# A change to a kernel

A Trainium2 kernel in Tile for eight cores. Each change is traced through the code before it is run; then its result is given, and at the end why.

## The inputs

From the reference program:

~~~python
D_MODEL = 1024
BATCH = 1
SEQ = 512
DEPTH = 1
CTX_LEN = 256
GRID_W = 64
W_R = 1280
H_R = 5
BW = W_R // H_R
LRU_C = 8.0
CONV_R = 4
CONV_R_LEFT = 2
W_G = 1024
H_G = 8
GC = W_G // H_G
CHUNK = 128
D_FF = 2816
N_MOD = 6
EPS = 1e-6
OFF_RX = 0
OFF_RG = OFF_RX + W_R
OFF_U = OFF_RG + W_R
OFF_V = OFF_U + W_G
OFF_GR = OFF_V + W_G
OFF_GG = OFF_GR + D_MODEL
N_IN = OFF_GG + D_MODEL
kernel_name = "hybrid_rglru_gmlp_convffn_diffusion_block"
_first_inputs = setup_float32
_narrow_inputs = setup_float32
~~~

The reference program's inputs, by name, type and shape, before any split over the cores:

~~~text
x: bfloat16 [1, 512, 1024]
c: bfloat16 [1, 1024]
ctx: bfloat16 [1, 256, 1024]
c_ctx: bfloat16 [1024]
w_mod: bfloat16 [1, 1024, 6144]
b_mod: bfloat16 [1, 6144]
g_norm1: bfloat16 [1, 1024]
w_in: bfloat16 [1, 1024, 6656]
conv_w: bfloat16 [1, 4, 1280]
conv_b: bfloat16 [1, 1280]
lru_lam: bfloat16 [1, 2, 1280]
lru_wa: bfloat16 [1, 2, 5, 256, 256]
lru_ba: bfloat16 [1, 2, 1280]
lru_wx: bfloat16 [1, 2, 5, 256, 256]
lru_bx: bfloat16 [1, 2, 1280]
g_v: bfloat16 [1, 1024]
w_s: bfloat16 [1, 8, 128, 128]
b_s: bfloat16 [1, 128, 8]
w_pr: bfloat16 [1, 1280, 1024]
w_pg: bfloat16 [1, 1024, 1024]
w_out: bfloat16 [1, 1024, 1024]
g_norm2: bfloat16 [1, 1024]
w_up: bfloat16 [1, 1024, 5632]
ffn_conv_w: bfloat16 [1, 3, 3, 2816]
ffn_conv_b: bfloat16 [1, 2816]
w_down: bfloat16 [1, 2816, 1024]
g_final: bfloat16 [1024]
~~~

## The kernel

This version passes the check below.

~~~python
from concourse import mybir
import concourse.bass as bass
from concourse.libnrt import PhysicalAddress, get_dma_mask_from_physical, logical_to_physical_core_id
from concourse.masks import make_identity
BF = mybir.dt.bfloat16
F32 = mybir.dt.float32
AF = mybir.ActivationFunctionType
OP = mybir.AluOpType
ET = mybir.EngineType
GROUP = [list(range(8))]
HEAD_SRC = [0, 2, 4, 5, 7]
EPS = 1e-6
NLE = "natural_log_exp_and_others"
UORD = (0, 2, 1, 3)
def input_shard_spec():
    return {}
def kernel(tc, ins, outs):
    nc = tc.nc
    out = outs[0]
    V, S, G, T, SY = nc.vector, nc.scalar, nc.gpsimd, nc.tensor, nc.sync
    def send(dst, src, name, **kw):
        with tc.collective(replica_groups=GROUP, shared_outs=[dst], sems=1) as cc:
            (recv,) = cc.sems
            n = cc.remote_dma_broadcast_einops(dst, src, remote_sem=recv, **kw)
            cc.wait_inc(recv, n, acquire=[dst])
    with (tc.sbuf_pool(name="sb", bufs=1) as sb, tc.psum_pool(name="ps", bufs=1) as ps,
          tc.manual_schedule(engines={ET.SP, ET.Activation, ET.PE, ET.DVE, ET.Pool})):
        def t(shape, dt, name, tag=None):
            return sb.tile(shape, dt, name=name, tag=tag or name)
        def bank(name):
            return ps.tile([128, 512], F32, name=name, tag="one", bufs=3)
        def bankb(name):
            return ps.tile([128, 1024], BF, name=name, tag="aux", bufs=1)
        def aux(name):
            return ps.tile([128, 512], F32, name=name, tag="aux", bufs=1)
        def big(name):
            return ps.tile([128, 1024], F32, name=name, tag="big", bufs=2)
        crow = t([16, 128], BF, "crow")
        rows = t([56, 128], BF, "rows")
        rows2 = t([17, 128], BF, "rows2")
        ident = t([128, 128], BF, "ident")
        r8 = lambda v: v.rearrange("(k p) -> k p", p=128)
        S.dma_start(out=crow[0:8, :], in_=r8(ins["c"][0]))
        S.dma_start(out=crow[8:16, :], in_=r8(ins["c_ctx"]))
        S.dma_start(out=rows[0:48, :], in_=r8(ins["b_mod"][0]))
        S.dma_start(out=rows[48:56, :], in_=r8(ins["g_norm1"][0]))
        S.preload_act_table_set(NLE)
        def index(eng):
            p = eng.snap(eng.partition_id(), min_val=0, max_val=7)
            h = nc.s_assert_within(eng.snap((p * 5) >> 3), 0, 4, skip_runtime_bounds_check_because="core index is below 8")
            return p, h
        pid, head = index(SY)
        make_identity(nc, ident[:])
        pidg, headg = index(G)
        lrow = t([11, 256], BF, "lrow")
        frow = t([10, 352], BF, "frow")
        bsrow = t([1, 128], BF, "bsrow")
        wsq = t([128, 128], BF, "wsq")
        hs_ = bass.ds(headg * 256, 256)
        G.dma_start(out=lrow[0:4, :], in_=ins["conv_w"][0][:, hs_])
        G.dma_start(out=lrow[4:5, :], in_=ins["conv_b"][0:1, hs_])
        G.dma_start(out=lrow[5:7, :], in_=ins["lru_lam"][0][:, hs_])
        G.dma_start(out=lrow[7:9, :], in_=ins["lru_ba"][0][:, hs_])
        G.dma_start(out=lrow[9:11, :], in_=ins["lru_bx"][0][:, hs_])
        wmA = t([128, 8, 256], BF, "wmA", "W4")
        wmB = t([128, 8, 512], BF, "wmB", "W8")
        xc = t([128, 6, 1024], BF, "xc", "X12")
        xo = t([64, 1024], BF, "xo")
        wr = t([128, 8, 1024], BF, "wr", "W16")
        wa = t([128, 2, 2, 256], BF, "wa")
        wx = t([128, 2, 2, 256], BF, "wx")
        wpr = t([128, 10, 1024], BF, "wpr", "W20")
        wpg = t([128, 8, 1024], BF, "wpg", "P16")
        wmod = ins["w_mod"][0].rearrange("(k p) n -> p k n", p=128)
        win = ins["w_in"][0].rearrange("(k p) n -> p k n", p=128)
        for k in range(0, 8, 4):
            SY.dma_start(out=wmA[:, k:k + 4, :], in_=wmod[:, k:k + 4, bass.ds(pid * 256, 256)])
        for i in range(4):
            SY.dma_start(out=xc[:, 2 + i, :], in_=ins["x"][0][i * 128:(i + 1) * 128, :])
        onesb = t([128, 128], BF, "onesb")
        V.memset(onesb[:], 1.0)
        epst = t([128, 1], F32, "epst")
        V.memset(epst[:], EPS)
        eps4 = t([128, 1], F32, "eps4")
        V.memset(eps4[:], 4 * EPS)
        qt = t([128, 1], F32, "qt")
        V.memset(qt[:], 0.25)
        pxp = [t([128, 776], BF, f"pxp{i}") for i in range(2)]
        for i in range(2):
            V.memset(pxp[i][:], 0.0)
        def warm(n, mov):
            p = bank("warm")
            for j in range(n):
                T.matmul(p[:], onesb[:], mov, start=(j == 0), stop=(j == n - 1))
        warm(4, pxp[0][:, 0:512])
        pc = bankb("pc")
        T.transpose(pc[:, 0:16], crow[:], ident[0:16, 0:16])
        e1 = t([128, 16], F32, "e1")
        S.activation(e1[:], pc[:, 0:16], AF.Exp, scale=-1.0)
        V.tensor_scalar(e1[:], e1[:], 1.0, None, OP.add)
        V.reciprocal(e1[:], e1[:])
        sc = t([128, 2, 8], BF, "sc")
        V.tensor_tensor(sc[:].rearrange("p a b -> p (a b)"), pc[:, 0:16], e1[:], OP.mult)
        def modcol(dst, w, blk, ncol):
            for k in range(8):
                T.matmul(dst, w[:, k, blk * 128:(blk + 1) * 128], sc[:, 0:ncol, k], start=(k == 0), stop=(k == 7))
        warm(4, pxp[0][:, 0:512])
        pm = bank("pm")
        for m in range(2):
            modcol(pm[:, 2 * m:2 * m + 2], wmA, m, 2)
        mA = t([128, 4], F32, "mA")
        V.tensor_copy(mA[:], pm[:, 0:4])
        V.tensor_copy(wr[:, 0, 0:1], mA[:, 0:1])
        gA = t([128, 16, 2], F32, "gA")
        send(gA[:].rearrange("p (r j) c -> p r (j c)", j=2), mA[:], "gA", repeat="R p f -> S p R f")
        prow = bankb("prow")
        T.transpose(prow[:, 0:56], rows[:], ident[0:56, 0:56])
        cols = t([128, 73], F32, "cols")
        lcol = t([128, 2, 12], F32, "lcol")
        warm(16, pxp[0][:, 0:512])
        G.dma_start(out=rows2[0:8, :], in_=r8(ins["g_norm2"][0]))
        G.dma_start(out=rows2[8:16, :], in_=r8(ins["g_final"]))
        G.dma_start(out=rows2[16:17, :], in_=ins["g_v"][0:1, bass.ds(pidg * 128, 128)])
        G.dma_start(out=frow[0:9, :], in_=ins["ffn_conv_w"][0].rearrange("a b c -> (a b) c")[:, bass.ds(pidg * 352, 352)])
        G.dma_start(out=frow[9:10, :], in_=ins["ffn_conv_b"][0:1, bass.ds(pidg * 352, 352)])
        G.dma_start(out=wsq[:], in_=ins["w_s"][0][bass.ds(pidg, 1)].rearrange("o a b -> (o a) b"))
        G.dma_start(out=bsrow[:], in_=ins["b_s"][0][:, bass.ds(pidg, 1)].rearrange("a o -> o a"), allow_slow_non_contiguous=True)
        gpad = [t([128, 10, 66], BF, f"gpad{i}") for i in range(3)]
        for i in range(3):
            G.memset(gpad[i][:], 0.0)
        for k in range(0, 8, 4):
            SY.dma_start(out=wr[:, k:k + 4, 0:256], in_=win[:, k:k + 4, bass.ds(head * 256, 256)])
        for i in range(2):
            SY.dma_start(out=xc[:, i, :], in_=ins["ctx"][0][i * 128:(i + 1) * 128, :])
        for k in range(0, 8, 4):
            SY.dma_start(out=wr[:, k:k + 4, 512:640], in_=win[:, k:k + 4, bass.ds(pid * 128 + 3584, 128)])
        for d in range(2):
            SY.dma_start(out=wa[:, d], in_=ins["lru_wa"][0][d, bass.ds(head, 1)].rearrange("o (k p) j -> p (o k) j", p=128))
            SY.dma_start(out=wx[:, d], in_=ins["lru_wx"][0][d, bass.ds(head, 1)].rearrange("o (k p) j -> p (o k) j", p=128))
        for k in range(0, 8, 4):
            SY.dma_start(out=wr[:, k:k + 4, 640:768], in_=win[:, k:k + 4, bass.ds(pid * 128 + 2560, 128)])
        SY.dma_start(out=xo[:], in_=ins["x"][0][bass.ds(pid * 64, 64), :])
        for k in range(0, 8, 4):
            SY.dma_start(out=wr[:, k:k + 4, 768:1024], in_=win[:, k:k + 4, bass.ds(pid * 256 + 4608, 256)])
        for k in range(0, 8, 4):
            SY.dma_start(out=wr[:, k:k + 4, 256:512], in_=win[:, k:k + 4, bass.ds(head * 256 + 1280, 256)])
        for k in range(0, 8, 2):
            SY.dma_start(out=wmB[:, k:k + 2, :], in_=wmod[:, k:k + 2, bass.ds(pid * 512 + 2048, 512)])
        for k in range(8):
            SY.dma_start(out=wpg[:, k, :], in_=ins["w_pg"][0][k * 128:(k + 1) * 128, :])
        for k in range(10):
            SY.dma_start(out=wpr[:, k, :], in_=ins["w_pr"][0][k * 128:(k + 1) * 128, :])
        ss = t([128, 6], F32, "ss")
        rs1 = t([128, 6], F32, "rs1")
        xs = t([128, 6, 1024], BF, "xs", "X16")
        def square(i, eng):
            if eng is S:
                S.activation(xs[:, i, :], xc[:, i, :], AF.Square, accum_out=ss[:, i:i + 1])
            else:
                V.scalar_tensor_tensor(xs[:, i, :], xc[:, i, :], 1.0, xc[:, i, :], OP.mult, OP.mult, accum_out=ss[:, i:i + 1])
        def rstd(s):
            S.activation(rs1[:, s], ss[:, s], AF.Ln, scale=1.0 / 1024, bias=epst[:])
            S.activation(rs1[:, s], rs1[:, s], AF.Exp, scale=-0.5)
        dg = t([128, 6, 128], BF, "dg")
        def scale(i):
            V.tensor_scalar(dg[:, i, :], ident[:], rs1[:, i:i + 1], None, OP.mult)
        square(2, S)
        square(3, V)
        V.tensor_copy(cols[:, 0:56], prow[:, 0:56])
        square(4, S)
        square(5, V)
        rstd(slice(2, 6))
        for i in range(2, 6):
            scale(i)
        s1 = t([128, 2, 8], F32, "s1")
        V.tensor_tensor(gA[:], gA[:], cols[:, 0:16].unsqueeze(2).to_broadcast([128, 16, 2]), OP.add)
        for c in range(2):
            V.scalar_tensor_tensor(s1[:, c, :], gA[:, 8:16, c], 1.0, cols[:, 48:56], OP.add, OP.mult)
        for i in range(2):
            T.transpose(prow[:, 64 + 12 * i:75 + 12 * i], lrow[:, i * 128:(i + 1) * 128], ident[0:11, 0:11])
        V.tensor_copy(lcol[:, :, 0:11], prow[:, 64:88].rearrange("p (a b) -> p a b", a=2)[:, :, 0:11])
        cdiag = t([128, 8, 128], BF, "cdiag")
        for j in range(4):
            for i in range(2):
                G.tensor_scalar(cdiag[:, 2 * j + i, :], ident[:], lcol[:, i, j:j + 1], None, OP.mult)
        hT = t([128, 8, 768], BF, "hT", "W12")
        ph = [bank(f"phx{k}") for k in range(3)] + [big("phx3"), big("phx5"), aux("phx7")]
        phx = [ph[0][:], ph[1][:], ph[2][:], ph[3][:, 0:512], ph[3][:, 512:1024], ph[4][:, 0:512], ph[4][:, 512:1024], ph[5][:]]
        for k in range(8):
            for i in range(4):
                T.matmul(phx[k][:, i * 128:(i + 1) * 128], xc[:, 2 + i, k * 128:(k + 1) * 128], dg[:, 2 + i, :], start=True, stop=True)
        def evac_x(k):
            dst = hT[:, k, 256:768]
            if k in (0, 2, 5, 7):
                S.activation(dst, phx[k], AF.Identity, scale=s1[:, 0, k:k + 1], bias=gA[:, k, 0:1])
            else:
                V.tensor_scalar(dst, phx[k], s1[:, 0, k:k + 1], gA[:, k, 0:1], OP.mult, OP.add)
        KO = (0, 1, 2, 3, 5, 4, 7, 6)
        for k in KO:
            evac_x(k)
        square(0, S)
        square(1, V)
        rstd(slice(0, 2))
        scale(0)
        scale(1)
        sp = t([128, 2, 2], F32, "sp")
        ab = t([128, 2, 2], F32, "ab")
        S.activation(ab[:], lcol[:, :, 5:7], AF.Abs)
        S.activation(ab[:], ab[:], AF.Exp, scale=-1.0)
        S.activation(ab[:], ab[:], AF.Ln, bias=1.0)
        V.tensor_scalar(sp[:], lcol[:, :, 5:7], -1.0, 0.0, OP.mult, OP.max)
        V.tensor_tensor(sp[:], sp[:], ab[:], OP.add)
        V.tensor_scalar(sp[:], sp[:], -4.0, None, OP.mult)
        hb = t([128, 2, 4], F32, "hb")
        V.tensor_scalar(hb[:], lcol[:, :, 7:11], 0.5, None, OP.mult)
        prx = [bank(f"prx{i}") for i in range(2)]
        for n, k in enumerate(KO):
            for i in range(2):
                T.matmul(prx[i][:], wr[:, k, i * 128:(i + 1) * 128], hT[:, k, 256:768], start=(n == 0), stop=(n == 7))
        phc = [big(f"phc{j}") for j in range(2)]
        for k in range(8):
            for i in range(2):
                T.matmul(phc[k // 4][:, k % 4 * 256 + i * 128:k % 4 * 256 + i * 128 + 128], xc[:, i, k * 128:(k + 1) * 128], dg[:, i, :], start=True, stop=True)
        S.copy(pxp[0][:, 261:773], prx[0][:])
        V.tensor_copy(pxp[1][:, 261:773], prx[1][:])
        for k in (0, 4, 1, 5, 2, 6, 3, 7):
            dst, src = hT[:, k, 0:256], phc[k // 4][:, k % 4 * 256:k % 4 * 256 + 256]
            if k < 4:
                S.activation(dst, src, AF.Identity, scale=s1[:, 1, k:k + 1], bias=gA[:, k, 1:2])
            else:
                V.tensor_scalar(dst, src, s1[:, 1, k:k + 1], gA[:, k, 1:2], OP.mult, OP.add)
        xr = [t([128, 1024], BF, f"xr{i}") for i in range(2)]
        pcx = []
        for i in range(2):
            p = bank(f"pcx{i}")
            for j in range(4):
                T.matmul(p[:], cdiag[:, 2 * j + i, :], pxp[i][:, 259 + j:771 + j], start=(j == 0), stop=(j == 3))
            pcx.append(p)
        prc = [big(f"prc{i}") for i in range(2)]
        for i in range(2):
            for k in range(8):
                T.matmul(prc[i][:, 0:256], wr[:, k, i * 128:(i + 1) * 128], hT[:, k, 0:256], start=(k == 0), stop=(k == 7))
        S.activation(xr[0][:, 256:768], pcx[0][:], AF.Identity, bias=lcol[:, 0, 4:5])
        V.tensor_scalar(xr[1][:, 256:768], pcx[1][:], lcol[:, 1, 4:5], None, OP.add)
        pv = bank("pv")
        def vmm(n):
            for k in range(8):
                T.matmul(pv[:, n * 128:(n + 1) * 128], hT[:, k, 256 + n * 128:384 + n * 128], wr[:, k, 512:640], start=(k == 0), stop=(k == 7))
        S.copy(pxp[0][:, 2:258], prc[0][:, 0:256])
        V.tensor_copy(pxp[1][:, 2:258], prc[1][:, 0:256])
        S.preload_act_table_set("exp_and_others")
        pcc = [big(f"pcc{i}") for i in range(2)]
        for i in range(2):
            for j in range(4):
                T.matmul(pcc[i][:, 0:256], cdiag[:, 2 * j + i, :], pxp[i][:, j:j + 256], start=(j == 0), stop=(j == 3))
        for i in range(2):
            V.tensor_scalar(xr[i][:, 0:256], pcc[i][:, 0:256], lcol[:, i, 4:5], None, OP.add)
        for i in range(2):
            V.tensor_copy(xr[i][:, 768:1024], xr[i][:, 0:256])
        vq = t([128, 512], F32, "vq", "yl")
        vt = t([128, 512], F32, "vt", "rgel")
        vg = t([128, 4, 128], BF, "vg")
        vgf = vg[:].rearrange("p a b -> p (a b)")
        def vgelu2():
            V.scalar_tensor_tensor(vgf, vt[:], 1.0, pv[:], OP.add, OP.mult)
        vss = t([128, 4], F32, "vss")
        vsq = t([128, 4, 128], BF, "vsq", "sq")
        vssg = t([128, 8, 4], F32, "vssg")
        aall = t([128, 4, 768], F32, "aall", "A12")
        gi, a2, a2p = {}, {}, {}
        fcol = t([128, 3, 10], F32, "fcol")
        fdiag = t([128, 9, 128], BF, "fdiag")
        gfd = t([128, 8, 128], BF, "gfd")
        def xmm(p, o):
            for k in range(8):
                T.matmul(p, wr[:, k, o:o + 128], hT[:, k, 256:768], start=(k == 0), stop=(k == 7))
        mt = {}
        def gates_pe(u):
            d, i = u // 2, u % 2
            pp = {}
            for nm, w in (("r", wa), ("i", wx)):
                pp[nm] = p = big("pg" + nm)
                for (o, a, n) in (((512, 256, 512),) if d == 0 else ((0, 256, 512),)):
                    for k in range(2):
                        T.matmul(p[:, o:o + n], w[:, d, k, i * 128:(i + 1) * 128], xr[k][:, a:a + n], start=(k == 0), stop=(k == 1))
            for nm, w in (("r", wa), ("i", wx)):
                for (o, a, n) in (((256, 0, 256),) if d == 0 else ((512, 768, 256),)):
                    for k in range(2):
                        T.matmul(pp[nm][:, o:o + n], w[:, d, k, i * 128:(i + 1) * 128], xr[k][:, a:a + n], start=(k == 0), stop=(k == 1))
            return pp
        def gates(u, pp):
            d, i = u // 2, u % 2
            full = lambda p: p[:, 256:1024] if d == 0 else p[:, 0:768]
            S.activation(aall[:, u, :], full(pp["r"]), AF.Tanh, scale=0.5, bias=hb[:, i, d:d + 1])
            gi[u] = t([128, 768], BF, f"gi{u}")
            S.activation(gi[u][:], full(pp["i"]), AF.Tanh, scale=0.5, bias=hb[:, i, 2 + d:3 + d])
            if u == 1:
                S.activation(vq[:], pv[:], AF.Square, scale=0.044715 ** 0.5)
                V.scalar_tensor_tensor(vt[:], vq[:], 1.0, pv[:], OP.add, OP.mult)
            x0 = 0 if d == 0 else 256
            V.scalar_tensor_tensor(gi[u][:], gi[u][:], 1.0, xr[i][:, x0:x0 + 768], OP.add, OP.mult)
            S.activation(aall[:, u, :], aall[:, u, :], AF.Exp, scale=sp[:, i, d:d + 1], bias=sp[:, i, d:d + 1])
            if u == 1:
                V.tensor_copy(mB[:], pm2[:, 0:4])
                V.tensor_copy(bsb[:], pm2[:, 128:256])
                S.activation(vt[:], vt[:], AF.Tanh, scale=0.7978845608028654)
                vgelu2()
            if d == 0:
                a2p[i] = t([128, 2, 768], F32, f"a2p{i}", ("a2p", "W8")[i])
            a2[u] = a2p[i][:, d, :]
            V.tensor_tensor(a2[u], aall[:, u, :], aall[:, u, :], OP.mult)
        def root(u):
            mt[u] = t([128, 768], BF, f"m{u}", f"m{UORD.index(u)}")
            S.activation(mt[u][:], a2[u], AF.Sqrt, scale=-0.25, bias=qt[:])
        def scan(u, M):
            if M:
                M.tensor_tensor(gi[u][:], gi[u][:], mt[u][:], OP.mult)
            hs[u] = t([128, 768], BF, f"hs{u}")
            if u < 2:
                V.tensor_tensor_scan(hs[u][:], aall[:, u, :], gi[u][:], 0.0, OP.mult, OP.add)
            else:
                V.tensor_tensor_scan(hs[u][:, ::-1], aall[:, u, ::-1], gi[u][:, ::-1], 0.0, OP.mult, OP.add)
        def y_add(i, E):
            E.tensor_tensor(yl[:, i, :], hs[i][:, 256:768], hs[2 + i][:, 0:512], OP.add)
        def y_mul(i, E):
            E.tensor_tensor(sB[:, i].rearrange("p s f -> p (s f)"), yl[:, i, :], rgel[:, i, :], OP.mult)
        hs = {}
        sA = t([128, 8, 3, 64], BF, "sA")
        sB = t([128, 2, 8, 64], BF, "sB")
        ug = t([128, 512], BF, "ug")
        yg = t([128, 4, 128], BF, "yg")
        s2 = t([128, 8], F32, "s2")
        m2h = t([128, 8], F32, "m2h")
        vr = t([128, 4], F32, "vr")
        pp0 = gates_pe(0)
        pf = bankb("pf")
        for i in range(3):
            n = 128 if i < 2 else 96
            T.transpose(pf[0:n, i * 10:i * 10 + 10], frow[:, i * 128:i * 128 + n], ident[0:10, 0:10])
        T.transpose(pf[:, 128:256], wsq[:], ident[:])
        T.transpose(pf[:, 256:273], rows2[:], ident[0:17, 0:17])
        for k in range(8):
            T.transpose(pf[:, 512 + k * 64:576 + k * 64], xo[:, k * 128:(k + 1) * 128], ident[0:64, 0:64])
        for i in range(3):
            n = 128 if i < 2 else 96
            V.tensor_copy(fcol[0:n, i, :], pf[0:n, i * 10:i * 10 + 10])
        V.tensor_copy(cols[:, 56:73], pf[:, 256:273])
        wsT = t([128, 128], BF, "wsT")
        V.tensor_copy(wsT[:], pf[:, 128:256])
        x1 = t([128, 8, 64], F32, "x1")
        V.tensor_copy(x1[:].rearrange("p a b -> p (a b)"), pf[:, 512:1024])
        gates(0, pp0)
        gates(2, gates_pe(2))
        vmm(0)
        vmm(1)
        pp1 = gates_pe(1)
        vmm(2)
        vmm(3)
        pm2 = aux("pm2")
        for m in range(4):
            modcol(pm2[:, m:m + 1], wmB, m, 1)
        T.matmul(pm2[:, 128:256], onesb[0:1, :], bsrow[:], start=True, stop=True)
        mB = t([128, 4], F32, "mB")
        bsb = t([128, 128], BF, "bsb")
        gB = t([128, 32], F32, "gB")
        with tc.collective(replica_groups=GROUP, shared_outs=[gB[:], vssg[:]], sems=2) as cc:
            gates(1, pp1)
            n0 = cc.remote_dma_broadcast_einops(gB[:].rearrange("p (r j) -> p r j", j=4), mB[:], remote_sem=cc.sems[0], repeat="R p f -> S p R f")
            cc.wait_inc(cc.sems[0], n0, acquire=[gB[:]])
            G.tensor_tensor(vsq[:], vg[:], vg[:], OP.mult)
            pp3 = gates_pe(3)
            S.preload_act_table(AF.Sqrt)
            for u in (0, 2, 1):
                root(u)
            scan(0, V)
            G.tensor_tensor(gi[2][:], gi[2][:], mt[2][:], OP.mult)
            V.tensor_reduce(vss[:], vsq[:], mybir.AxisListType.X, OP.add)
            n1 = cc.remote_dma_broadcast_einops(vssg[:], vss[:], remote_sem=cc.sems[1], repeat="R p f -> S p R f")
            cc.wait_inc(cc.sems[1], n1, acquire=[vssg[:]])
        G.tensor_tensor(gB[:], gB[:], cols[:, 16:48], OP.add)
        shb = t([128, 8], BF, "shb")
        G.tensor_copy(shb[:], gB[:, 8:16])
        scan(2, None)
        S.preload_act_table_set("exp_and_others")
        gates(3, pp3)
        scan(1, G)
        G.tensor_tensor(vssg[:, 0:4, :], vssg[:, 0:4, :], vssg[:, 4:8, :], OP.add)
        G.tensor_tensor(vssg[:, 0:2, :], vssg[:, 0:2, :], vssg[:, 2:4, :], OP.add)
        G.tensor_tensor(vr[:], vssg[:, 0, :], vssg[:, 1, :], OP.add)
        pu = bank("pu")
        xmm(pu[:], 640)
        pgt = [bank(f"pgate{j}") for j in range(2)]
        xmm(pgt[0][:], 768)
        xmm(pgt[1][:], 896)
        prg = big("prg")
        for i in range(2):
            xmm(prg[:, i * 512:(i + 1) * 512], 256 + 128 * i)
        S.preload_act_table(AF.Sqrt)
        root(3)
        S.activation(vr[:], vr[:], AF.Sqrt, scale=1.0 / 1024, bias=eps4[:])
        V.reciprocal(vr[:], vr[:])
        S.preload_act_table(AF.Gelu_apprx_tanh)
        rgel = t([128, 2, 512], BF, "rgel2", "rgel")
        yl = t([128, 2, 512], BF, "yl2", "yl")
        for i in range(2):
            S.activation(rgel[:, i, :], prg[:, i * 512:(i + 1) * 512], AF.Gelu_apprx_tanh)
        S.activation(ug[:], pu[:], AF.Gelu_apprx_tanh)
        rB = t([128, 2, 8, 64], BF, "rB", "xr0")
        rA = t([128, 8, 3, 64], BF, "rA", "W4")
        with tc.collective(replica_groups=GROUP, shared_outs=[rB[:], rA[:]], sems=3) as cc:
            y_add(0, G)
            G.tensor_tensor(vg[:], vg[:], vr[:].unsqueeze(2).to_broadcast([128, 4, 128]), OP.mult)
            wout = t([128, 8, 1024], BF, "wout", "X16")
            wup = t([128, 8, 2, 352], BF, "wup", "X12")
            wu = ins["w_up"][0].rearrange("(k p) (g n) -> p k g n", p=128, g=2)
            for k in range(0, 8, 2):
                for g in range(2):
                    SY.dma_start(out=wup[:, k:k + 2, g, :], in_=wu[:, k:k + 2, g, bass.ds(pid * 352, 352)])
            for k in range(8):
                SY.dma_start(out=wout[:, k, :], in_=ins["w_out"][0][k * 128:(k + 1) * 128, :])
            wshr = t([128, 2, 352], BF, "wshr", "pxp0")
            pws = big("pws")
            for g in range(2):
                if g == 1:
                    psx = aux("psx")
                    for n in range(4):
                        T.matmul(psx[:, n * 128:(n + 1) * 128], vg[:, n, :], wsT[:], start=True, stop=True)
                for k in range(8):
                    T.matmul(pws[:, g * 512:g * 512 + 352], shb[:, k:k + 1].to_broadcast([128, 128]), wup[:, k, g, :], start=(k == 0), stop=(k == 7))
            for j in range(2):
                S.activation(sA[:, :, j, :], pgt[j][:].rearrange("p (s f) -> p s f", s=8), AF.Tanh, scale=0.5)
            S.preload_act_table_set(NLE)
            scan(3, V)
            y_mul(0, V)
            y_add(1, V)
            y_mul(1, V)
            V.scalar_tensor_tensor(yg[:], psx[:].rearrange("p (a b) -> p a b", a=4), cols[:, 72:73], bsb[:].unsqueeze(1).to_broadcast([128, 4, 128]), OP.mult, OP.add)
            V.tensor_tensor(sA[:, :, 2, :], yg[:].rearrange("p a (s f) -> p (a s) f", f=64), ug[:].rearrange("p (s f) -> p s f", s=8), OP.mult)
            for i in range(2):
                n = cc.remote_dma_broadcast_einops(rB[:, i], sB[:, i], remote_sem=cc.sems[i], rearrange="R p S f -> S p R f")
                cc.wait_inc(cc.sems[i], n, acquire=[rB[:, i]])
            n = cc.remote_dma_broadcast_einops(rA[:], sA[:], remote_sem=cc.sems[2], rearrange="R p S a f -> S p R a f")
            cc.wait_inc(cc.sems[2], n, acquire=[rA[:]])
        S.activation(wshr[:], pws[:].rearrange("p (g f) -> p g f", g=2)[:, :, 0:352], AF.Identity, scale=1.0 / 128)
        for j in range(8):
            S.activation(gfd[:, j, :], ident[:], AF.Identity, scale=cols[:, 64 + j:65 + j])
        for j in range(9):
            G.tensor_scalar(fdiag[:, j, :], ident[:], fcol[:, 0, j:j + 1], None, OP.mult)
        wd0 = t([128, 8, 1024], BF, "wd0", "W16")
        wd1 = t([128, 6, 1024], BF, "wd1", "W12")
        wd2 = t([128, 6, 1024], BF, "wd2", "A12")
        wd3 = t([128, 4, 1024], BF, "wd3", "W8")
        wdt = {}
        for r in range(8):
            wdt[0, r] = wd0[:, r, :]
            wdt[1, r] = wd1[:, r, :] if r < 6 else wd3[:, r - 6, :]
            wdt[2, r] = wd2[:, r, :] if r < 6 else wd3[:, r - 4, :]
        def loaddown(i, rs=range(8)):
            n = 128 if i < 2 else 96
            for r in rs:
                SY.dma_start(out=wdt[i, r][0:n, :], in_=ins["w_down"][0][r * 352 + i * 128:r * 352 + i * 128 + n, :])
        def hold(w, src):
            V.tensor_copy(w[0:96, :, 0:1], src.unsqueeze(1).to_broadcast([96, w.shape[1], 1]))
        b3 = lambda p: p[:].rearrange("p (a b) -> p a b", a=8)
        hold(wd0[:, 0:6, :], rB[0:96, 1, 0, 0:1])
        loaddown(0, range(6))
        V.scalar_tensor_tensor(s2[:], gB[:, 16:24], 1.0, cols[:, 56:64], OP.add, OP.mult)
        V.tensor_scalar(m2h[:], gB[:, 0:8], 0.5, None, OP.mult)
        ms2 = t([128, 8], F32, "ms2")
        V.tensor_tensor(ms2[:], m2h[:], s2[:], OP.mult)
        x1s = t([128, 8, 64], F32, "x1s", "W8")
        V.tensor_tensor(x1s[:], x1[:], s2[:].unsqueeze(2).to_broadcast([128, 8, 64]), OP.mult)
        mg = t([128, 8, 64], F32, "mg")
        g4 = lambda a: a.rearrange("p (r j) f -> p r j f", j=2)
        mr = t([128, 8, 64], F32, "mr", "cdiag")
        mm = t([128, 8, 64], BF, "mm")
        ppr = bank("ppr")
        for i in range(2):
            for b in range(8):
                for k in range(i, 10, 2):
                    T.matmul(ppr[:, b * 64:(b + 1) * 64], wpr[:, k, b * 128:(b + 1) * 128], rB[:, i, HEAD_SRC[k // 2], :], start=(b == 0 and k == 0), stop=(b == 7 and k == 9))
        V.scalar_tensor_tensor(g4(mr[:]), rA[:, 0:4, 0:2, :], 1.0, g4(b3(ppr)), OP.add, OP.mult)
        for h in range(2):
            ppg = bank("ppg")
            for b in range(4):
                bb = 4 * h + b
                for r in range(8):
                    T.matmul(ppg[:, b * 64:(b + 1) * 64], wpg[:, r, bb * 128:(bb + 1) * 128], rA[:, r, 2, :], start=(r == 0), stop=(r == 7))
            hh = slice(4 * h, 4 * h + 4)
            V.scalar_tensor_tensor(g4(mg[:, hh, :]), rA[:, 4 + 2 * h:6 + 2 * h, 0:2, :], 1.0, ppg[:, 0:256].rearrange("p (r j f) -> p r j f", r=2, j=2), OP.add, OP.mult)
            V.tensor_tensor(mm[:, hh, :], mg[:, hh, :], mr[:, hh, :], OP.add)
        sq = t([128, 8, 64], BF, "sq2", "sq")
        pss = aux("pss")
        h2o = t([128, 8, 64], BF, "h2o")
        w20 = t([128, 20, 512], BF, "w20", "W20")
        h2 = [w20[:, 0:2, :].rearrange("p a b -> p (a b)").rearrange("p (r k f) -> p r k f", r=8, k=2)]
        h2 += [t([128, 8, 2, 64], BF, f"h2{q}", ("", "h2b", "rgel", "sB")[q])[:] for q in range(1, 4)]
        Lo = t([128, 64], F32, "Lo")
        Lr = t([128, 8, 64], F32, "Lr", "a2p")
        N3 = (128, 128, 96)
        pfg = [bank(f"pfg{i}") for i in range(3)]
        def upmm(p, g, i, ks):
            n = N3[i]
            for k in ks:
                T.matmul(p[0:n, :], wup[:, k, g, i * 128:i * 128 + n], h2[k // 2][:, :, k % 2, :], start=(k == 0), stop=False)
        def upend(p, g, i):
            n = N3[i]
            T.matmul(p[0:n, :], wshr[:, g, i * 128:i * 128 + n], std[:], start=False, stop=True)
        v3 = lambda a: a.rearrange("p (a b) -> p a b", a=8)
        def gate_in(i):
            n = N3[i]
            V.tensor_tensor(gpad[i][0:n, 1:9, 1:65], v3(pfg[i][0:n, :]), v3(r2b[0:n, :]), OP.mult)
        rC = [t([128, 8, 64], BF, f"rC{i}") for i in range(3)]
        def gel(i, src):
            n = N3[i]
            gl = t([128, 512], BF, f"gl{i}", f"m{i}")
            S.activation(gl[0:n, :], src, AF.Gelu_apprx_tanh, bias=fcol[0:n, i, 9:10])
            return gl
        def conv(i, d, nt):
            n = N3[i]
            p = big(f"pfc{i}")
            for j in range(nt):
                a, b = j // 3, j % 3
                T.matmul(p[0:n, 0:512], fdiag[0:n, d + j, 0:n], gpad[i][0:n, a:a + 8, b:b + 64], start=(j == 0), stop=(j == nt - 1))
            return p
        def gelacc(i):
            return gel(i, tp(i, 0))
        def tp(i, j):
            return w20[0:N3[i], 2 + 9 * (i - 1) + j, :] if i else t0[:, j - 6, :]
        t0 = t([128, 3, 512], BF, "t0")
        def prod(i, js, E):
            n = N3[i]
            for j in js:
                a, b = j // 3, j % 3
                src, w = gpad[i][0:n, a:a + 8, b:b + 64], fcol[0:n, i, j:j + 1]
                if E is S:
                    S.activation(v3(tp(i, j)), src, AF.Identity, scale=w)
                else:
                    E.tensor_scalar(v3(tp(i, j)), src, w, None, OP.mult)
        def add(i, *pairs, E=V):
            for a, b in pairs:
                E.tensor_tensor(tp(i, a), tp(i, a), tp(i, b), OP.add)
        def up(i):
            p = bank("pfu")
            upmm(p, 1, i, range(8))
            upend(p, 1, i)
            return p
        def norm(i, gl, E):
            n = N3[i]
            E.tensor_tensor(gl[0:n, :], gl[0:n, :], r2h[0:n, :], OP.mult)
        po = [big(f"po{h}") for h in range(2)]
        with tc.collective(replica_groups=GROUP, shared_outs=[h2[q] for q in range(4)] + [Lr[:]], sems=5) as cc:
            for h, kk in ((0, range(4)), (1, range(4)), (0, range(4, 8)), (1, range(4, 8))):
                for b in range(4):
                    bb = 4 * h + b
                    for k in kk:
                        T.matmul(po[h][:, b * 64:(b + 1) * 64], wout[:, k, bb * 128:(bb + 1) * 128], mm[:, k, :], start=(b == 0 and k == 0), stop=(b == 3 and k == 7))
            for q in range(4):
                for k in (2 * q, 2 * q + 1):
                    V.scalar_tensor_tensor(h2o[:, k, :], po[q // 2][:, k % 4 * 64:k % 4 * 64 + 64], ms2[:, k:k + 1], x1s[:, k, :], OP.mult, OP.add)
                n = cc.remote_dma_broadcast_einops(h2[q].rearrange("p r k f -> p r (k f)"), h2o[:, 2 * q:2 * q + 2, :].rearrange("p k f -> p (k f)"),
                                                   remote_sem=cc.sems[q], repeat="R p f -> S p R f")
                cc.wait_inc(cc.sems[q], n, acquire=[h2[q]])
            for h in range(2):
                hh = slice(4 * h, 4 * h + 4)
                for b in range(4):
                    bb = 4 * h + b
                    V.scalar_tensor_tensor(x1[:, bb, :], po[h][:, b * 64:(b + 1) * 64], m2h[:, bb:bb + 1], x1[:, bb, :], OP.mult, OP.add)
                S.activation(sq[:, hh, :], x1[:, hh, :], AF.Square)
            warm(6, mm[:].rearrange("p a b -> p (a b)"))
            for i in (1, 0):
                upmm(pfg[i], 0, i, range(2))
            for k in range(8):
                T.matmul(pss[:, 0:64], onesb[:], sq[:, k, :], start=(k == 0), stop=(k == 7))
            S.activation(Lo[:], pss[:, 0:64], AF.Ln, scale=1.0 / 1024, bias=epst[:])
            n = cc.remote_dma_broadcast_einops(Lr[:], Lo[:], remote_sem=cc.sems[4], repeat="R p f -> S p R f")
            cc.wait_inc(cc.sems[4], n, acquire=[Lr[:]])
        ya = t([64, 2, 8, 512], BF, "ya", "P16")
        G.memset(ya[:], 0.0)
        std = t([128, 512], BF, "std", "pxp1")
        r2b = t([128, 512], F32, "r2b", "xr1")
        lrf = Lr[:].rearrange("p a b -> p (a b)")
        S.activation(std[:], lrf, AF.Exp, scale=0.5)
        S.activation(r2b[:], lrf, AF.Exp, scale=-0.5)
        S.preload_act_table(AF.Gelu_apprx_tanh)
        r2h = t([128, 512], BF, "r2h")
        S.copy(r2h[:], r2b[:])
        for w in (wd0[:, 6:8, :], wd1, wd3[:, 0:2, :]):
            hold(w, Lr[0:96, 0, 0:1])
        loaddown(0, range(6, 8))
        loaddown(1)
        upmm(pfg[2], 0, 2, range(2))
        for q in (1, 2):
            for i in (1, 0, 2):
                upmm(pfg[i], 0, i, range(2 * q, 2 * q + 2))
        for i in (1, 0, 2):
            upmm(pfg[i], 0, i, range(6, 8))
            upend(pfg[i], 0, i)
            gate_in(i)
        with tc.collective(replica_groups=GROUP, shared_outs=[rC[i][0:N3[i]] for i in range(3)], sems=3) as cc:
            def exchange(i, gl, pu_):
                n = N3[i]
                a = t([128, 8, 64], BF, f"act{i}")
                V.tensor_tensor(a[0:n].rearrange("p s f -> p (s f)"), pu_[0:n, :], gl[0:n, :], OP.mult)
                m = cc.remote_dma_broadcast_einops(rC[i][0:n], a[0:n], remote_sem=cc.sems[i], rearrange="R p S f -> S p R f")
                cc.wait_inc(cc.sems[i], m, acquire=[rC[i][0:n]])
                for w in ((wd2[:, 0:5, :],), (wd2[:, 5:6, :], wd3[:, 2:4, :]), ())[i]:
                    hold(w, a[0:96, 0, 0:1])
                if i < 2:
                    loaddown(2, range(5 * i, 5 + 3 * i))
            prod(1, range(6), S)
            prod(1, (7, 8), G)
            add(1, (7, 8), E=G)
            prod(0, (6, 7, 8), V)
            add(0, (7, 8), (6, 7))
            p0 = conv(0, 0, 6)
            V.tensor_tensor(tp(0, 6), tp(0, 6), p0[:, 0:512], OP.add)
            g0 = gel(0, tp(0, 6))
            norm(0, g0, G)
            u0 = up(0)
            u1 = up(1)
            prod(2, (0, 1, 2), S)
            prod(1, (6,), V)
            add(1, (0, 1), (2, 3), (0, 2), (4, 5), (0, 4), (0, 6))
            exchange(0, g0, u0)
            add(1, (0, 7))
            g1 = gelacc(1)
            norm(1, g1, G)
            prod(2, (3, 4, 5), S)
            prod(2, (6, 7, 8), V)
            add(2, (7, 8), (6, 7), (0, 1))
            exchange(1, g1, u1)
            add(2, (2, 6), (3, 4), (0, 2), (3, 5), (0, 3))
            g2 = gelacc(2)
            norm(2, g2, V)
            u2 = up(2)
            exchange(2, g2, u2)
        S.preload_act_table_set(NLE)
        zp = [aux("za"), bank("zb"), bank("zc")]
        zc = {b: ((0, b) if b < 4 else (1 + (b - 4) // 2, b % 2)) for b in range(8)}
        for i in range(3):
            n = N3[i]
            for b in range(8):
                p, o = zc[b]
                for r in range(8):
                    T.matmul(zp[p][:, o * 64:(o + 1) * 64], wdt[i, r][0:n, b * 128:(b + 1) * 128], rC[i][0:n, r, :],
                             start=(i == 0 and o == 0 and r == 0), stop=(i == 2 and b in (3, 5, 7) and r == 7))
        x2 = t([128, 8, 64], BF, "x2")
        sq2 = t([128, 8, 64], BF, "sq3", "sq")
        pt = [big(f"pt{h}") for h in range(2)]
        zt = t([128, 6, 64], F32, "zt", "mg")
        V.tensor_tensor(zt[:, 0:4, :], zp[0][:, 0:256].rearrange("p (a b) -> p a b", a=4), gB[:, 24:28].unsqueeze(2).to_broadcast([128, 4, 64]), OP.mult)
        V.tensor_tensor(x2[:, 0:4, :], zt[:, 0:4, :], x1[:, 0:4, :], OP.add)
        for k in (4, 5):
            S.activation(zt[:, k, :], zp[1][:, (k - 4) * 64:(k - 3) * 64], AF.Identity, scale=gB[:, 24 + k:25 + k])
        for k in (6, 7):
            V.scalar_tensor_tensor(x2[:, k, :], zp[2][:, (k - 6) * 64:(k - 5) * 64], gB[:, 24 + k:25 + k], x1[:, k, :], OP.mult, OP.add)
        V.tensor_tensor(x2[:, 4:6, :], zt[:, 4:6, :], x1[:, 4:6, :], OP.add)
        for c in (slice(0, 4), slice(6, 8), slice(4, 6)):
            S.activation(sq2[:, c, :], x2[:, c, :], AF.Square)
        ps3 = bank("ps3")
        def tr(k):
            T.matmul(pt[k // 4][0:64, k % 4 * 128:k % 4 * 128 + 128], x2[:, k, :], gfd[:, k, :], start=True, stop=True)
        def ssq(k):
            T.matmul(ps3[0:64, 0:1], sq2[:, k, :], onesb[:, 0:1], start=(k == 0), stop=(k == 5))
        for k in (0, 1, 2, 3, 6, 7):
            tr(k)
        for k in (0, 1, 2, 3):
            ssq(k)
        for k in (4, 5):
            tr(k)
        for k in (6, 7, 4, 5):
            ssq(k)
        r3 = t([64, 1], F32, "r3")
        S.activation(r3[:], ps3[0:64, 0:1], AF.Ln, scale=1.0 / 1024, bias=epst[0:64, :])
        S.activation(r3[:], r3[:], AF.Exp, scale=-0.5)
        yo = t([64, 1024], BF, "yo", "yl")
        ov = out[0].rearrange("(r t) (h d) -> t h r d", t=64, h=2)
        S.activation(yo[:, 0:512], pt[0][0:64, 0:512], AF.Identity, scale=r3[:])
        V.tensor_scalar(yo[:, 512:1024], pt[1][0:64, 0:512], r3[:], None, OP.mult)
        with tc.collective(replica_groups=GROUP, shared_outs=[ya[:]], sems=2) as cc:
            for arm in tc.SwitchCoreId([ET.Pool]):
                rank = arm.logical % 8
                me = arm.pa.phys
                phys = [logical_to_physical_core_id(arm.logical - rank + r, arm.node_id_4) for r in range(8)]
                to = PhysicalAddress.from_phys(phys[0], node_id=arm.node_id_4)
                if rank:
                    for h in range(2):
                        cc.remote_dma(ya[:, h, rank, :], yo[:, h * 512:(h + 1) * 512], remote_sem=cc.sems[h],
                                      pid=to.pnc, routing_id=to.rid, dma_engine_mask=get_dma_mask_from_physical(me, phys[0]))
                else:
                    cc.wait_entry_barrier(synchronizes=[ya[:]])
                    n = sum(get_dma_mask_from_physical(p, phys[0]).bit_count() for p in phys[1:])
                    for h in range(2):
                        cc.wait_inc(cc.sems[h], n, acquire=[ya[:, h]])
        for h in range(2):
            S.dma_start(out=ov[:, h, 0, :], in_=yo[:, h * 512:(h + 1) * 512])
        for h in range(2):
            SY.dma_start(out=ov[:, h, 1:8, :], in_=ya[:, h, 1:8, :])
~~~

## The check

Each version is built for the chip and then run in the instruction-level simulator with its race detector on. The run must end, and the outputs must be finite and agree with the reference within bounds. A version can fail by a data race, a semaphore race, a deadlock, NaN or inf, wrong values, a read of memory that it has not written, or a refusal by the build. The simulator fills memory that was never written with NaN and refuses most reads of bytes that still belong to an earlier tile. Tile gives a tile its slot at its first write; tiles of one tag take their slots in the order in which the code first writes them, while other ready work may be reordered; a deadlock over slots is found when the kernel is built. The race detector takes semaphore waits and drains, with what follows from them, as order. Queue order serves between TensorE's matmuls and transposes, except in the row-tile case below; on another engine it does not order a compute instruction's write after an earlier compute instruction's read, whatever the distance. It also counts as data races, when nothing orders them, two engines on one PSUM bank and 32-partition quadrant, reads included; two matmuls from different row tiles of one tiling mode into one bank and quadrant; and two Pool instructions in which different Q7 cores both read or both write the same 16 partitions, the cores being counted from each operand's start partition. A wait on an engine's compute instruction covers its earlier compute instructions. Most reads of SBUF or PSUM bytes last written under another tensor's name are refused, padding included.

## Change 1, to the kernel above

~~~diff
--- before.py
+++ after.py
@@ -576,7 +576,6 @@
             n = cc.remote_dma_broadcast_einops(Lr[:], Lo[:], remote_sem=cc.sems[4], repeat="R p f -> S p R f")
             cc.wait_inc(cc.sems[4], n, acquire=[Lr[:]])
         ya = t([64, 2, 8, 512], BF, "ya", "P16")
-        G.memset(ya[:], 0.0)
         std = t([128, 512], BF, "std", "pxp1")
         r2b = t([128, 512], F32, "r2b", "xr1")
         lrf = Lr[:].rearrange("p a b -> p (a b)")
~~~

### Trace

1. One hunk. It removes `G.memset(ya[:], 0.0)`, the Pool write directly after `ya = t([64, 2, 8, 512], BF, "ya", "P16")`. Buffer touched: `ya`, pool tag `P16`, bufs 1, shared with `wpg`. No PSUM bank, semaphore, shape or index changes.

2. Size and former holder of the slot. `wpg` is `[128, 8, 1024]` bf16, which is 8*1024*2 = 16384 bytes per partition on 128 partitions. `ya` is 2*8*512*2 = 16384 bytes per partition on partitions 0 to 63. So every byte of `ya` lies on a byte that `SY.dma_start(out=wpg[:, k, :], ...)` filled for k = 0 to 7. The tag total does not change.

3. Does `ya` still get a slot? Its first write moves from the memset to the last collective, which names `shared_outs=[ya[:]]`. That collective stands after all `wpg` readers: the `ppg` matmuls run for h = 0, 1, b = 0..3, r = 0..7, and their results pass through `mg`, `mm`, `po` to `x1` and, by way of the exchange, to `yo`. The allocation has a place to happen in code order, and no other `P16` tile follows. No slot cycle shows.

4. Is the removed wait needed for order? The memset waited for PE to finish reading `wpg`. A peer's write into core 0's `ya` depends on the collective's entry handling. Rank 0's `ppg` reads also precede its own part in the exchanges whose data other ranks need: `mm` feeds `h2o`, which is broadcast, and each peer's `yo` depends on it. The late write therefore cannot overtake core 0's `wpg` reads. This suspicion closes.

5. Who writes `ya` on core 0? In the switch, rank r from 1 to 7 issues `cc.remote_dma(ya[:, h, rank, :], yo[:, h * 512:(h + 1) * 512], ...)` with `pid=to.pnc`, where `to` is built from `phys[0]`. First trip, rank 1: blocks `[:, 0, 1]` and `[:, 1, 1]`. Middle, rank 4: `[:, h, 4]`. Last, rank 7: `[:, h, 7]`. Core 0 thus receives blocks 1 to 7 of both halves, each 64 partitions by 512 elements, and waits with `cc.wait_inc(cc.sems[h], n, acquire=[ya[:, h]])`. Block 0 has no writer, but `in_=ya[:, h, 1:8, :]` skips it. On core 0 the reads are covered.

6. Who writes `ya` on cores 1 to 7? Every `remote_dma` is aimed at `phys[0]`; none targets another core. The `if rank:` arm only sends. Searching the rest of the code for `ya`: the tile line, the collective, and the final reads. With the memset gone there is no writer of `ya` bytes on those seven cores.

7. Do cores 1 to 7 read it? The closing lines are `for h in range(2): SY.dma_start(out=ov[:, h, 1:8, :], in_=ya[:, h, 1:8, :])`. They stand outside the `SwitchCoreId` loop and have no condition on the core, so every core issues both. On core 1, h = 0, the DMA reads partitions 0 to 63, elements 512 to 4095 of the half, bytes 1024 to 8191 of the row; h = 1 reads bytes 9216 to 16383. In step 2 those bytes were last written as `wpg`.

8. Could the collective's `shared_outs` or `acquire` count as a local write? These describe dependencies; they place no data in core 1's SBUF, and core 1's arm carries no `acquire` at all. The check refuses most reads of bytes last written under another tensor's name. Before the change, the zeros made the bytes belong to `ya` on all eight cores, so the store on cores 1 to 7 was legal although its content was meaningless. That was the job of the removed line.

9. Other effects. Pool loses one instruction between the `Lr` collective and the `prod` work; no explicit semaphore count includes it, since `n` sums only DMA engine masks. `hold` and `loaddown` touch other tags. Nothing else rests on the memset.

10. Weighing. Step 7 happens on every schedule on seven cores: a read of `wpg` leftovers under the name `ya`. Races and slot cycles found no support. A finite wrong output would need the stale read to be permitted first. The forecast is a refused read in the final store.

Verdict before the run: it reads memory that it has not written, or goes out of bounds (chance of passing: 6 in 100).

### Result

The version read memory that it had not written, or went out of bounds.

~~~text
concourse.bass_interp.WorkerFailure: Worker process crashed during simulation: 2 (exit code 1), 4 (exit code 1), 6 (exit code 1)
Worker 2 raised RuntimeError: Attempt to read data for sbuf tensor ya_1114 (id: 115) accessed memory that's potentially conflicting with
- wpg_136 (line 29, id: 22)
(The other workers' errors are in this exception's `raised`, and on stderr.)
~~~

## Why change 1 failed

Another version passed the same check. Against the failing version:

~~~diff
--- before.py
+++ after.py
@@ -575,7 +575,7 @@
             S.activation(Lo[:], pss[:, 0:64], AF.Ln, scale=1.0 / 1024, bias=epst[:])
             n = cc.remote_dma_broadcast_einops(Lr[:], Lo[:], remote_sem=cc.sems[4], repeat="R p f -> S p R f")
             cc.wait_inc(cc.sems[4], n, acquire=[Lr[:]])
-        ya = t([64, 2, 8, 512], BF, "ya", "P16")
+        ya = wpg[0:64].rearrange("p a b -> p (a b)").rearrange("p (h r f) -> p h r f", h=2, r=8)
         std = t([128, 512], BF, "std", "pxp1")
         r2b = t([128, 512], F32, "r2b", "xr1")
         lrf = Lr[:].rearrange("p a b -> p (a b)")
@@ -677,7 +677,7 @@
         ov = out[0].rearrange("(r t) (h d) -> t h r d", t=64, h=2)
         S.activation(yo[:, 0:512], pt[0][0:64, 0:512], AF.Identity, scale=r3[:])
         V.tensor_scalar(yo[:, 512:1024], pt[1][0:64, 0:512], r3[:], None, OP.mult)
-        with tc.collective(replica_groups=GROUP, shared_outs=[ya[:]], sems=2) as cc:
+        with tc.collective(replica_groups=GROUP, shared_outs=[ya], sems=2) as cc:
             for arm in tc.SwitchCoreId([ET.Pool]):
                 rank = arm.logical % 8
                 me = arm.pa.phys
@@ -688,7 +688,7 @@
                         cc.remote_dma(ya[:, h, rank, :], yo[:, h * 512:(h + 1) * 512], remote_sem=cc.sems[h],
                                       pid=to.pnc, routing_id=to.rid, dma_engine_mask=get_dma_mask_from_physical(me, phys[0]))
                 else:
-                    cc.wait_entry_barrier(synchronizes=[ya[:]])
+                    cc.wait_entry_barrier(synchronizes=[ya])
                     n = sum(get_dma_mask_from_physical(p, phys[0]).bit_count() for p in phys[1:])
                     for h in range(2):
                         cc.wait_inc(cc.sems[h], n, acquire=[ya[:, h]])
~~~

The message names a read of `ya_1114` that met bytes of `wpg_136`. With `G.memset(ya[:], 0.0)` gone, the only writers of `ya` are `cc.remote_dma(ya[:, h, rank, :], ...)`, all aimed at `phys[0]`, so only core 0 receives data. Yet `SY.dma_start(out=ov[:, h, 1:8, :], in_=ya[:, h, 1:8, :])` stands outside the switch and runs on every core. Under tag `P16`, `ya` (2*8*512*2 = 16384 bytes per partition) lies on `wpg` (8*1024*2 = 16384), so cores 1 to 7 read weights under a name that never wrote them. Workers 2, 4 and 6 crashed; only worker 2's text is shown.

The repair's `ya = wpg[0:64].rearrange(...)` makes the buffer a view of `wpg`, so those bytes are read under the name that wrote them; the other hunks only adapt `ya[:]` to a view. It silences the check: cores 1 to 7 still store weight bytes, as they stored zeros before. Those stores were already meaningless there, since only core 0 gathers all ranks' rows. A chip holds no tile names and would copy old bytes, while core 0's blocks 1 to 7 are received and waited for. By the code only the checker objects; neither version was run on a chip.

The trace in hindsight. Step 7 decided it, with step 6: an unconditional store on seven cores whose `ya` nobody writes. Recounted, its byte ranges hold: block 0 is 512*2 = 1024 bytes, so h = 0 reads 1024 to 8191 and h = 1 reads 9216 to 16383. Step 3's doubt about the slot is settled: the program was built and reached simulation. Step 4 rested partly on how the collective's entry works inside; the result reports no race but stopped at the read, so this version does not settle it. Step 10's "seven cores" is supported for three crashed workers, with a text for one.

To carry over. When an initialising memset is removed from a tile that shares a tag, list for every core who writes the tile and who reads it: a receive buffer filled on one core only may still be read unconditionally on the others.
